# A change to a kernel

A Trainium2 kernel in raw Bass. Each change is traced through the code before it is run; then its result is given, and at the end why.

## The inputs

From the reference program:

~~~python
D_MODEL = 2048
BATCH = 1
SEQ = 256
DEPTH = 1
GRID_W = 64
N_META = 16
EPS = 1e-6
NEG_INF = -1e30
NA_HEADS = 8
NA_HEAD_DIM = 128
NA_WIN_ROWS = 8
NA_WIN_COLS = 16
NA_COL_BLOCK = 16
NA_KEY_COLS = NA_COL_BLOCK + NA_WIN_COLS
MLA_HEADS = 8
MLA_Q_RANK = 512
MLA_KV_RANK = 256
MLA_NOPE_DIM = 128
MLA_ROPE_DIM = 64
MLA_V_DIM = 128
MLA_QK_DIM = MLA_NOPE_DIM + MLA_ROPE_DIM
ROPE_THETA = 10000.0
Q_BLOCK = 128
D_FF = 5632
CONV_W = 3
NA_WIDTH = NA_HEADS * NA_HEAD_DIM
MLA_WIDTH = MLA_HEADS * MLA_V_DIM
D_MIX = NA_WIDTH + MLA_WIDTH
IN_COLS = 3 * NA_WIDTH + MLA_Q_RANK + MLA_KV_RANK + MLA_ROPE_DIM
IN_SPLITS = [NA_WIDTH, 2 * NA_WIDTH, 3 * NA_WIDTH, 3 * NA_WIDTH + MLA_Q_RANK, 3 * NA_WIDTH + MLA_Q_RANK + MLA_KV_RANK]
HEAD_DIM = 128
MOBA_HEADS = 8
MOBA_BLOCK = 256
MOBA_TOPK = 3
MOBA_Q_CHUNK = 32
SB_HEADS = 8
SB_Q_BLOCK = 128
POOL_WINDOWS = (2, 4, 8, 16)
POOL_GROUPS = len(POOL_WINDOWS)
POOL_GROUP = 256
POOL_WIDTH = POOL_GROUP * POOL_GROUPS
N_BRANCH = 3
def setup_inputs(seed=0):
    out = dict(first_inputs(seed))
    for name, value in second_inputs(seed + 1).items():
        if name != "x":
            out[name + "_2"] = value
    return out
def setup_inputs(seed=0):
    import zlib
    import numpy as np
    out = dict(_drawn_inputs(seed))
    spreads = {}
    factors = {'conv_b': 8.0,
     'norm_mix_2': 6.208,
     'norm_ffn_2': 17.829,
     'pool_scale_2': 8.0,
     'norm_final_2': 7.919,
     'rel_bias_2': 4.884}
    for name, (base, spread) in spreads.items():
        noise = np.random.default_rng([zlib.crc32(name.encode()), seed]).standard_normal(out[name].shape)
        drawn = base * np.exp(spread * noise) if base else spread * noise
        out[name] = __import__('jax').numpy.asarray(drawn.astype(out[name].dtype))
    for name, factor in factors.items():
        out[name] = (out[name] * factor).astype(out[name].dtype)
    return out
~~~

## The kernel

This version passes the check below. Parts that the changes do not touch are left out, as marked.

~~~python
from contextlib import ExitStack
import numpy as np
import concourse.bass as bass
from concourse import mybir
F32 = mybir.dt.float32
F32R = mybir.dt.float32r
ACT = mybir.ActivationFunctionType
ALU = mybir.AluOpType
AX_X = mybir.AxisListType.X
P = 128
D = 2048
DB = D // P
META = 16
SEQ = 256
L = META + SEQ
Q0 = META - 2
NQ = L - Q0
QT = 3
QR = NQ // QT
# ... lines 20 to 23 left out
HEADS = 8
# ... lines 25 to 33 left out
ROPE = 64
# ... lines 35 to 40 left out
GC = 512
CE = 1024
RING = 4
WARM = 7
AHEAD = 2
CD = DB // 2
CF = FFB // 2
# ... lines 48 to 56 left out
    def past(self, chunks, groups):
        return At(self.n + chunks, self.g + groups)
# ... lines 59 to 62 left out
def chunks_behind(at, j=0):
    return at.n + j if isinstance(at, At) else at.i * at.chunks + (at.first.n + j)
def groups_behind(at, per, j=0):
# ... lines 66 to 70 left out
def slot_of(at, j):
    return (at.n + j if isinstance(at, At) else at.first.n + j) % RING
# ... lines 73 to 76 left out
def build(nc, hT, wts, vecs, ident, ones, tril, triu, cos_sin, na_bias, relT, onehot,
# ... lines 78 to 80 left out
    with ExitStack() as ctx:
        def sb(name, shape, dt=F32):
            return ctx.enter_context(nc.sbuf_tensor(name, shape, dt))
        def sem(name):
            return ctx.enter_context(nc.semaphore(name))
        h = sb("h", [P, DB, L])
        xh = sb("xh", [P, DB, L], F32R)
        xl = sb("xl", [P, DB, L], F32R)
        raw = sb("raw", [P, RING, CE])
        whi = sb("whi", [P, RING, CE], F32R)
        wlo = sb("wlo", [P, RING, CE], F32R)
        vec = sb("vec", [P, NVEC])
        ident_s = sb("ident_s", [P, P])
        ones_s = sb("ones_s", [P, P])
        rstd = sb("rstd", [P, L])
# ... lines 96 to 98 left out
        small = sb("small", [P, 4, 3])
# ... lines 100 to 105 left out
        def at(name, offset, shape, dt=F32):
            return nc.alloc_sbuf_tensor_at(name, shape, dt, offset=arena + offset)
# ... lines 108 to 123 left out
        sq2 = at("sq2", T0, [P, 2, L])
        qn = at("qn", T0 + 2176, [P, L])
        kn = at("kn", T0 + 3264, [P, L])
        qr = at("qr", T0 + 4352, [P, L])
        kr = at("kr", T0 + 5440, [P, L])
        vc = at("vc", T0 + 6528, [P, L])
        vt = at("vt", T0 + 7616, [P, 3, P])
        sx = at("sx", T0 + 9152, [P, 3, L])
        pt = at("pt", T0 + 12416, [P, 3, NQ])
        sqr = at("sqr", T0 + 12416, [ROPE, L])
# ... lines 134 to 136 left out
        mq = at("mq", T0, [P, 3, SEQ])
# ... lines 138 to 141 left out
        osq_na = at("osq_na", 38080, [P, NQ])
        spare = quads[:].rearrange("p a e n -> p (a e n)")
        sx_na = spare[:, 0:3 * L].rearrange("p (t n) -> p t n", t=3)
        pt_na = spare[:, 3 * L:3 * (L + NQ)].rearrange("p (t n) -> p t n", t=3)
        vt_na = spare[:, 3 * (L + NQ):3 * (L + NQ + P)].rearrange("p (t n) -> p t n", t=3)
        small_na = spare[:, 3 * (L + NQ + P):3 * (L + NQ + P) + 12].rearrange("p (k t) -> p k t", k=4)
        ss_na = rs_a
        dist = quad_a[0:HEADS].rearrange("p e n -> p (e n)")[:, 0:DISTS + 1]
        onehot_s = at("onehot_s", T0 + 2048, [BUCKETS, DISTS + 1])
        neg_s = at("neg_s", T0 + 4096, [HEADS, DISTS + 1])
        relT_s = at("relT_s", T0 + 6144, [BUCKETS, HEADS])
        bias = at("bias", 26112, [P, 3, NA_WIDE])
        bias2 = at("bias2", T0 + 4352, [P, 2, SEQ])
        acth = at("acth", 0, [P, FFB, SEQ], F32R)
        actl = at("actl", FFB * SEQ * 4, [P, FFB, SEQ], F32R)
        qkvu = at("qkvu", 0, [P, 56, SEQ])
        yah = at("yah", 57344, [P, HEADS, SEQ], F32R)
        yal = at("yal", 65536, [P, HEADS, SEQ], F32R)
        ph = at("ph", 0, [P, HEADS, SEQ], F32R)
        pl = at("pl", 8192, [P, HEADS, SEQ], F32R)
        pool_a = at("pool_a", 6 * 1024, [P, 2, SEQ])
        pool_b = at("pool_b", 14 * 1024, [P, 2, SEQ])
        SBN = 3 * P
        sbz = at("sbz", 16384, [P, SBN])
        sbl = at("sbl", 17920, [P, SBN])
        sbs = at("sbs", 19456, [P, SBN])
        sbsl = at("sbsl", 19456, [P, SBN], F32R)
        sbv = at("sbv", 20992, [P, 2, P])
# ... lines 170 to 172 left out
        invc = sb("invc", [P, 4, META])
# ... lines 174 to 181 left out
        acc = ctx.enter_context(nc.psum_tensor("acc", [P, 4, 512], F32))
        aux = ctx.enter_context(nc.psum_tensor("aux", [P, 4, 512], F32))
        cos_s, sin_s, kpe, kpe_sq = (tab[:, k, :] for k in range(4))
        kpe_g = quad_b[0:ROPE, 3, :]
        raw_landed = [sem(f"raw_landed{s}") for s in range(RING)]
        hi_ready, lo_ready = sem("hi_ready"), sem("lo_ready")
        chunk_used = sem("chunk_used")
        block_done = sem("block_done")
        bank_free = sem("bank_free")
        vec_landed, consts_landed, eps_ready = sem("vec_landed"), sem("consts_landed"), sem("eps_ready")
        h_half_landed = sem("h_half_landed")
        h_landed = [sem(f"h_landed{q}") for q in range(4)]
        warm_ready = sem("warm_ready")
        cq_scaled = sem("cq_scaled")
        xh_ready = sem("xh_ready")
        sq_ready, sq_used = sem("sq_ready"), sem("sq_used")
        x_ready = sem("x_ready")
        ss_ready, ss_sum, rs_ready = sem("ss_ready"), sem("ss_sum"), sem("rs_ready")
        lat_hi, lat_ready, lat_sum, lat_rs = sem("lat_hi"), sem("lat_ready"), sem("lat_sum"), sem("lat_rs")
        lat_added = sem("lat_added")
        silu_in, silu_out = sem("silu_in"), sem("silu_out")
        act_hi, act_ready = sem("act_hi"), sem("act_ready")
        bias_landed, bias_free = sem("bias_landed"), sem("bias_free")
        dist_landed, dist_sum, dist_ready, dist_stored = (
            sem("dist_landed"), sem("dist_sum"), sem("dist_ready"), sem("dist_stored"))
        tables_landed = sem("tables_landed")
        pool_step, pool_ready = sem("pool_step"), sem("pool_ready")
        tri_ready = sem("tri_ready")
        yb_hi, gate_out = sem("yb_hi"), sem("gate_out")
        m_sum, m_hi, m_ready = sem("m_sum"), sem("m_hi"), sem("m_ready")
        hg_ready, out_ready, stored = sem("hg_ready"), sem("out_ready"), sem("stored")
        STEPS = ("sqn", "sq", "sqa", "vc", "sums", "rs", "qk", "vtp", "vt", "scores", "sx", "exp", "p", "pt", "ptc", "ptd", "pv", "out", "done")
        S = {k: {s: sem(f"{k}_{s}") for s in STEPS} for k in ("na", "mla", "moba")}
        SB = {s: sem(f"sb_{s}") for s in ("copy", "z", "v", "zs", "ln", "sp", "sh", "sl", "cum", "u", "exp", "a", "pv", "out", "done")}
        class Att:
            def __init__(self, kind, rows, tiles, keys, key_rows, scale, sx, pt, vt, osq, small, ss, windows=None):
                self.sx, self.pt, self.vt, self.osq, self.small, self.ss = sx, pt, vt, osq, small, ss
                self.kind, self.rows, self.tiles, self.keys, self.scale = kind, rows, tiles, keys, scale
                self.nq = rows * tiles
                windows = windows or [(0, (t + 1) * rows if kind == "moba" else keys) for t in range(tiles)]
                last = max(end for _, end in windows)
                self.kt = [(k // key_rows, k, min(key_rows, last - k)) for k in range(0, last, key_rows)]
# ... lines 224 to 226 left out
                self.kt_of = [[(kt, k - a, min(nk, b - k)) for kt, k, nk in self.kt if a <= k < b] for a, b in windows]
# ... lines 228 to 234 left out
        MOBA = Att("moba", P, SEQ // P, SEQ, P, float(P) ** -0.5, sx, pt, vt, osq, small, ss)
# ... lines 236 to 243 left out
        AT_DOWN = AT_FFN.past(11 * 2 * CD, 22)
        AT_IN2 = AT_DOWN.past(4 * CF, 4)
# ... lines 246 to 266 left out
        def flat(ap):
            return ap.rearrange("p e n -> p (e n)")
        block = ctx.enter_context(nc.Block())
        @block.sync
        def _(sp):
            def load(n, slot):
                sp.dma_start(raw[:, slot, :], wts[bass.ds(n, 1)].rearrange("c p f -> p (c f)"))\
                    .then_inc(raw_landed[slot], 16)
# ... lines 275 to 289 left out
            sp.wait_ge(lo_ready, 1)
# ... lines 291 to 293 left out
            sp.wait_ge(lo_ready, 2)
            load(5, 1)
            sp.wait_ge(lo_ready, 3)
# ... lines 297 to 299 left out
            sp.wait_ge(lo_ready, 4)
            load(7, 3)
            with sp.Fori(2, NCH // RING) as i:
                for s in range(RING):
                    sp.wait_ge(lo_ready, i * RING + (s + 1 - RING))
# ... lines 305 to 310 left out
        def _(pool):
# ... lines 312 to 319 left out
            pool.wait_ge(chunk_used, AT_QKV.n)
# ... lines 321 to 326 left out
            pool.wait_ge(chunk_used, AT_IN2.n + 1)
# ... lines 328 to 334 left out
            pool.wait_ge(MOBA.s["done"], HEADS + 1)
            pool.dma_start(tril_s[:], tril).then_inc(tables_landed, 16)
            pool.wait_ge(bank_free, 4 + 4 * AT_MERGEA.g)
# ... lines 338 to 362 left out
        def _(act):
            def high_part(at, j):
                j += AHEAD
                act.wait_ge(raw_landed[slot_of(at, j)], loads_of_slot(at, j) * 16)
                if not (isinstance(at, At) and at.n + j < RING):
                    act.wait_ge(chunk_used, chunks_behind(at, j - RING + 1))
                act.activation(whi[:, slot_of(at, j), :], raw[:, slot_of(at, j), :], ACT.Copy).then_inc(hi_ready, 1)
# ... lines 370 to 372 left out
            def inv_rms(dst, src, n_features, wait, wait_n, done):
                act.wait_ge(wait, wait_n)
                act.activation(dst, src, ACT.Ln, scale=1.0 / n_features, bias=eps_s[:, 0:1])
                act.drain()
                act.activation(dst, dst, ACT.Exp, scale=-0.5).then_inc(done, 1)
            def residual(at, b0, gain, cols, dst_cols, chunks, first=0, ahead=False):
# ... lines 379 to 381 left out
                for ob in range(4):
                    act.wait_ge(bank_free, groups_behind(at, 4, 4 + ob + 1))
# ... lines 384 to 398 left out
            def copy_transposed(a, hd):
                act.wait_ge(a.s["pt"], hd + 1)
                r = a.kt[0][2]
                if a is not MOBA:
                    act.activation(a.pt[0:r, 0:2, 0:a.nq], aux[0:r, 0:2, 0:a.nq], ACT.Copy).then_inc(a.s["ptc"], 1)
# ... lines 404 to 407 left out
            def copy_values_transposed(a):
                r, r2 = a.kt[0][2], a.kt[2][2]
                act.activation(flat(a.vt[0:r, 0:2, :]), aux[0:r, 3, 0:2 * P], ACT.Copy)
                act.activation(a.vt[0:r2, 2, :], aux[0:r2, 3, 2 * P:3 * P], ACT.Copy).then_inc(a.s["vt"], 1)
            def outputs(a, hd, dst, gain):
# ... lines 413 to 419 left out
                act.activation(a.osq[:], aux[:, 3, 0:NQ], ACT.Square).then_inc(a.s["out"], 1)
            def mla_squares(hd):
                act.activation(sq2[:, 0, :], flat(qnope[:, bass.ds(hd, 1), :]), ACT.Square)
                act.activation(sq2[:, 1, :], flat(knope[:, bass.ds(hd, 1), :]), ACT.Square).then_inc(MLA.s["sqn"], 1)
                act.activation(vc[:], flat(vmla[:, bass.ds(hd, 1), :]), ACT.Copy)
            def mla_rope_squares(hd):
                act.activation(sqr[:], flat(qrope[:, bass.ds(hd, 1), :]), ACT.Square)
                act.activation(qg[:], flat(qrope[:, bass.ds(hd, 1), :]), ACT.Copy,
                               scale=vec[0:ROPE, VEC["q_rope_g"]:VEC["q_rope_g"] + 1]).then_inc(MLA.s["sq"], 1)
            def na_squares(hd):
                act.wait_ge(bank_free, 4 + 4 * (AT_QKV.g + 3 * (hd // 4) + 2))
                act.activation(sq2_na[:], qkv[:, 0:2 * HEADS, :].rearrange("p (s e) n -> p s e n", e=HEADS)
                               [:, :, hd, :], ACT.Square).then_inc(NA.s["sq"], 1)
            def na_values(hd):
                act.wait_ge(bank_free, 4 + 4 * (AT_QKV.g + 3 * (hd // 4) + 3))
                v = qkv[:, 2 * HEADS + hd, :]
                act.activation(in_columns(vc_na[:, META:L]), by_column(v[:, META:L]), ACT.Copy)
                act.activation(both_ends(vc_na[:]), twice(v[:, 0:META]), ACT.Copy).then_inc(NA.s["vc"], 1)
# ... lines 438 to 456 left out
            for ob in range(4):
                if ob < 3:
                    act.wait_ge(block_done, ob + 1)
                else:
                    act.wait_ge(chunk_used, CD)
                act.activation(quad_a[:, ob, Q0:L], acc[:, ob, 0:NQ], ACT.Copy).then_inc(bank_free, 1)
            high_part(AT_CKV, 0)
            inv_rms(rstd[:], aux[:, 3, 0:L], D, ss_sum, 1, rs_ready)
            def latent(at, k0, blocks, gain, c0):
                act.wait_ge(bank_free, groups_behind(at, 4, 4 + 4))
# ... lines 467 to 472 left out
            latent(AT_CQ, 0, CQB, VEC["cq_g"], Q0).then_inc(lat_hi, 1)
# ... lines 474 to 486 left out
            act.wait_ge(bank_free, 4 + 4 * AT_QKV.g)
# ... lines 488 to 550 left out
            act.drain()
            act.activation(rs_a[:, 0:2], osq_na[:, 0:2], ACT.Exp, scale=-0.5)
            act.activation(by_column(rs_a[:, 2:NQ]), in_columns(osq_na[:, 2:NQ]), ACT.Exp, scale=-0.5).then_inc(rs_ready, 1)
# ... lines 554 to 560 left out
            def ffn(start, turn0, k, before_silu):
                def turn(at, i, first):
# ... lines 563 to 567 left out
                    act.wait_ge(bank_free, groups_behind(at, 4, 4 + 8))
                    act.activation(acth[:, bass.ds(i * 4, 4), :], quad_a[:, :, 0:SEQ], ACT.Copy).then_inc(act_hi, 1)
                turn(start, 0, True)
                with act.Fori(1, 11) as i:
# ... lines 572 to 574 left out
            with act.Fori(0, 2) as i:
                for k in range(2):
                    residual(shifted(Turn(AT_DOWN, i, 2 * CF, 2), k * CF, k), i * 8 + 4 * k, "mix2_g", slice(META, L),
                             slice(0, SEQ), CF, 1, True)
            act.preload_act_table_set(LN_EXP)
            norm_in_first_group(AT_IN2, 5, 1)
            with act.Fori(1, 6) as i:
                high_parts(Turn(AT_IN2, i, CD, 1), CD)
            act.wait_ge(bank_free, 4 + 4 * AT_IN2S.g)
            with act.Fori(0, HEADS) as i:
                at = Turn(AT_IN2S, i, CD, 1)
                act.activation(mq[:], qkvu[:, 0:3 * HEADS, :].rearrange("p (s e) n -> p s e n", e=HEADS)
                               [:, :, bass.ds(i, 1), :].rearrange("p s e n -> p s (e n)"), ACT.Copy)\
                    .then_inc(MOBA.s["qk"], 1)
                for j in range(CD):
                    high_part(at, j)
                    if j == 0:
                        act.wait_ge(MOBA.s["scores"], i + 1)
                        act.activation(flat(vt[:, 0:2, :]), aux[:, 3, 0:2 * P], ACT.Copy).then_inc(MOBA.s["vt"], 1)
                    elif j == 1:
                        exponentials(MOBA, i)
                    elif j == 3:
                        copy_transposed(MOBA, i)
                    elif j == 5:
                        act.wait_ge(MOBA.s["pv"], i + 1)
                        act.activation(flat(yah[:, bass.ds(i, 1), :]), aux[:, 3, 0:SEQ], ACT.Copy).then_inc(MOBA.s["out"], 1)
            def gate(at):
                act.wait_ge(bank_free, groups_behind(at, 4, 4 + 4))
                act.activation(quad_a[:, :, 0:SEQ], quad_a[:, :, 0:SEQ], ACT.Sigmoid).then_inc(gate_out, 1)
            act.wait_ge(MOBA.s["done"], HEADS + 1)
            act.wait_ge(tables_landed, 48)
            act.activation(ones_r[:], ones_s[:], ACT.Copy)
            act.activation(tril_r[:], tril_s[:], ACT.Copy).then_inc(tri_ready, 1)
            with act.Fori(0, 4) as i:
                at = Turn(AT_MERGEA, i, CD + CH, 2)
                for j in range(CD + CH):
                    hd, step = i * 2 + j // 6, j % 6
                    if step == 0:
                        act.activation(sbkv[:], qkvu[:, 4 * HEADS:6 * HEADS, :].rearrange("p (s e) n -> p s e n", e=HEADS)
# ... lines 614 to 616 left out
                    if step == 0:
                        act.wait_ge(SB["z"], hd + 1)
                        act.activation(flat(sbv[:]), aux[:, 1, 0:2 * P], ACT.Copy).then_inc(SB["v"], 1)
                        act.wait_ge(SB["zs"], hd + 1)
                        act.activation(sbl[:], sbz[:], ACT.Abs)
                        act.drain()
                        act.activation(sbl[:], sbl[:], ACT.Exp, scale=-1.0)
                        act.drain()
# ... lines 625 to 628 left out
                    elif step == 5:
                        act.wait_ge(SB["pv"], hd + 1)
                        act.activation(flat(ych[:, bass.ds(hd, 1), :]), aux[:, 3, 0:SEQ], ACT.Copy).then_inc(SB["out"], 1)
                    if j == CD - 1:
                        gate(at)
                    if j in (1, CD):
                        act.wait_ge(SB["sp"], hd + 1)
                        act.activation(sbsh[:], sbs[:], ACT.Copy).then_inc(SB["sh"], 1)
                    if j == CD:
                        act.preload_act_table_set(LN_EXP)
            for g in range(2):
                high_parts(AT_POOL.past(g, g), 1)
                for ob in range(4):
                    if ob < 3:
                        act.wait_ge(block_done, 3 * (AT_POOL.g + g) + ob + 1)
                    else:
                        act.wait_ge(chunk_used, AT_POOL.n + g + 1)
# ... lines 646 to 651 left out
            for i in range(4):
# ... lines 653 to 659 left out
                act.activation(mh[:, 4 * i:4 * i + 4, :], msum[:, 4 * i:4 * i + 4, :], ACT.Copy).then_inc(m_hi, 1)
# ... lines 661 to 668 left out
            for k in range(3):
                residual(AT_DOWN2.past(k * CF, k), 4 * k, None, slice(META, L), None, CF, min(k, 1), True)
                act.drain()
# ... lines 672 to 676 left out
            for ob in range(4):
                act.wait_ge(bank_free, groups_behind(at, 4, 4 + ob + 1))
                act.activation(quad_b[:, ob, 0:SEQ], h[:, DB - 4 + ob, META:L], ACT.Square).then_inc(sq_ready, 1)
# ... lines 680 to 683 left out
        def _(dve):
            def low_part(at, j):
                j += AHEAD
                dve.wait_ge(hi_ready, chunks_behind(at, j + 1))
                dve.tensor_tensor(wlo[:, slot_of(at, j), :], raw[:, slot_of(at, j), :],
                                  whi[:, slot_of(at, j), :].bitcast(F32), ALU.subtract).then_inc(lo_ready, 1)
            def low_parts(at, count, first=0):
                for j in range(first, count):
                    low_part(at, j)
            def wait_block(at, chunks, ob):
                if ob < 3:
                    dve.wait_ge(block_done, groups_behind(at, 3, ob + 1))
                else:
                    dve.wait_ge(chunk_used, chunks_behind(at, chunks))
            def times_rms(at, chunks, dst, cols, scale=None, rows=P):
                scale = rstd if scale is None else scale
                n = cols.stop - cols.start
                for ob in range(4):
                    wait_block(at, chunks, ob)
                    dve.tensor_tensor(dst(ob), acc[0:rows, ob, 0:n], scale[0:rows, cols], ALU.mult)\
                        .then_inc(bank_free, 1)
            def add_squares(n):
                for half in (2, 1):
                    dve.tensor_tensor(quad_b[:, 0:half, 0:n], quad_b[:, 0:half, 0:n], quad_b[:, half:2 * half, 0:n], ALU.add)
                    dve.drain()
                return dve.tensor_tensor(ss[:, L - n:L], ss[:, L - n:L], quad_b[:, 0, 0:n], ALU.add)
            def residual(at, b0, chunks, gain, cols, dst_cols, xh0, sq0, scale=None, first=0, ahead=False):
                low_parts(at, chunks, first)
                n = cols.stop - cols.start
                for ob in range(4):
                    wait_block(at, chunks, ob)
                    src = acc[:, ob, 0:n]
                    if scale is not None:
                        dve.tensor_tensor(quad_a[:, ob, 0:n], src, scale[:, 0:n], ALU.mult)
                        dve.drain()
                        src = quad_a[:, ob, 0:n]
                    hb = flat(h[:, bass.ds(b0 + ob, 1), cols])
                    dve.tensor_tensor(hb, src, hb, ALU.add).then_inc(bank_free, 1)
# ... lines 722 to 735 left out
            def scaled_scores(a, hd, bias=None, bias_ready=None):
                R, T, K = a.rows, a.tiles, a.keys
                dve.wait_ge(a.s["scores"], hd + 1)
                if bias is None:
                    dve.tensor_reduce(a.small[0:R, 3, 0:T], aux[0:R, 0:T, 0:K], AX_X, ALU.max, negate=True)
                    dve.drain()
# ... lines 742 to 749 left out
                dve.drain()
# ... lines 751 to 753 left out
            def probabilities(a, hd):
# ... lines 755 to 757 left out
                dve.drain()
# ... lines 759 to 766 left out
            def outputs(a, hd, hi, lo, gain):
# ... lines 768 to 777 left out
                dve.tensor_tensor(a.ss[:, Q0:L], a.ss[:, Q0:L], a.osq[:], ALU.add).then_inc(a.s["done"], 1)
            def rotated(dst, src):
                dve.drain()
                dve.tensor_tensor(dst[0:ROPE // 2], src[ROPE // 2:ROPE], sin_s[ROPE // 2:ROPE], ALU.mult)
                dve.tensor_tensor(dst[ROPE // 2:ROPE], src[0:ROPE // 2], sin_s[0:ROPE // 2], ALU.mult)
                dve.drain()
                dve.tensor_tensor(src, src, cos_s, ALU.mult)
                dve.drain()
                dve.tensor_tensor(dst, dst, src, ALU.add)
            def add_key_rope_squares(hd):
                dve.wait_ge(MLA.s["sqn"], hd + 1)
                dve.tensor_tensor(sq2[0:ROPE, 1, :], sq2[0:ROPE, 1, :], kpe_sq, ALU.add)
            def add_query_rope_squares(hd):
                dve.wait_ge(MLA.s["sq"], hd + 1)
                dve.tensor_tensor(sq2[0:ROPE, 0, :], sq2[0:ROPE, 0, :], sqr[:], ALU.add).then_inc(MLA.s["sqa"], 1)
            def mla_normed(hd):
                dve.wait_ge(MLA.s["rs"], hd + 1)
                dve.scalar_tensor_tensor(qn[:, 0:NQ], flat(qnope[:, bass.ds(hd, 1), Q0:L]),
                                         vec[:, VEC["q_nope_g"]:VEC["q_nope_g"] + 1], sq2[:, 0, Q0:L],
                                         ALU.mult, ALU.mult)
                dve.scalar_tensor_tensor(kn[:], flat(knope[:, bass.ds(hd, 1), :]),
                                         vec[:, VEC["k_nope_g"]:VEC["k_nope_g"] + 1], sq2[:, 1, :],
                                         ALU.mult, ALU.mult)
                for half in (slice(0, ROPE), slice(ROPE, P)):
                    dve.tensor_tensor(kr[half], kpe, sq2[0:ROPE, 1, :], ALU.mult)
                dve.drain()
                dve.tensor_tensor(qr[ROPE:P, QR:2 * QR], sqr[:, Q0 + QR:Q0 + 2 * QR], sq2[0:ROPE, 0, Q0 + QR:Q0 + 2 * QR], ALU.mult)
                dve.tensor_tensor(qr[0:ROPE, 0:NQ], sqr[:, Q0:L], sq2[0:ROPE, 0, Q0:L], ALU.mult)\
                    .then_inc(MLA.s["qk"], 1)
            def na_normed(hd):
                dve.wait_ge(NA.s["rs"], hd + 1)
                q, k, rq, rk = qkv[:, hd, :], qkv[:, HEADS + hd, :], sq2_na[:, 0, :], sq2_na[:, 1, :]
                gq, gk = (vec[:, VEC[g]:VEC[g] + 1] for g in ("na_q_g", "na_k_g"))
                dve.scalar_tensor_tensor(qn_na[:, 0:2], q[:, Q0:META], gq, rq[:, Q0:META], ALU.mult, ALU.mult)
                dve.scalar_tensor_tensor(in_columns(qn_na[:, 2:NQ]), by_column(q[:, META:L]), gq, by_column(rq[:, META:L]),
                                         ALU.mult, ALU.mult)
                dve.scalar_tensor_tensor(both_ends(kn_na[:]), twice(k[:, 0:META]), gk, twice(rk[:, 0:META]),
                                         ALU.mult, ALU.mult)
                dve.scalar_tensor_tensor(in_columns(kn_na[:, META:L]), by_column(k[:, META:L]), gk, by_column(rk[:, META:L]),
# ... lines 817 to 820 left out
            for q in (qnope[:, :, 0:Q0], qrope[:, :, 0:Q0], qkv[:, 0:HEADS, 0:Q0]):
                dve.memset(q, 0.0)
            dve.drain()
            dve.sem_inc(bank_free, 4)
# ... lines 825 to 847 left out
            dve.wait_ge(rs_ready, 1)
# ... lines 849 to 861 left out
            dve.drain()
            dve.tensor_tensor(quad_b[:, 0, Q0:L], quad_b[:, 0, Q0:L], quad_b[:, 1, Q0:L], ALU.add).then_inc(lat_added, 1)
            low_parts(AT_CKV, CD, 4)
            for k in range(CKVB):
                wait_block(AT_CKV, CD, k)
                dve.tensor_tensor(quad_a[:, k, :], acc[:, k, 0:L], rstd[:], ALU.mult).then_inc(bank_free, 1)
            wait_block(AT_CKV, CD, 3)
            dve.tensor_tensor(kpe, acc[0:ROPE, 2, 0:L], rstd[0:ROPE, :], ALU.mult).then_inc(bank_free, 2)
# ... lines 870 to 876 left out
            for g in range(3):
# ... lines 878 to 890 left out
                for ob in range(4):
                    wait_block(at, 2, ob)
                    dve.tensor_tensor(qrope[:, 2 * ob, Q0:L], acc[0:ROPE, ob, 0:NQ], rs_a[0:ROPE, Q0:L], ALU.mult)
                    dve.tensor_tensor(qrope[:, 2 * ob + 1, Q0:L], acc[ROPE:P, ob, 0:NQ], rs_a[ROPE:P, Q0:L], ALU.mult)\
                        .then_inc(bank_free, 1)
# ... lines 896 to 904 left out
            for j in range(6 * CD):
                hd, step = j // 6, j % 6
                na = hd - 4
                def evict_group():
                    if j % CD == CD - 1:
                        half, part = divmod(j // CD, 3)
# ... lines 911 to 958 left out
            def add_to_h(hd):
                dve.drain()
                hq = h[:, 4 * (hd - 4):4 * (hd - 3), Q0:L]
                dve.tensor_tensor(hq, hq, oq[:], ALU.add)
            for hd in range(4, HEADS):
                at = AT_OUTB.past((hd - 4) * CH, hd - 4)
                if hd == 4:
                    outputs(MLA, HEADS - 1, mixbh, mixbl, VEC["out_g"] + HEADS)
                    dve.drain()
# ... lines 968 to 979 left out
                if hd == 4:
                    dve.wait_ge(rs_ready, 2)
                    dve.memset(ss[:], 0.0)
                for ob in range(4):
                    wait_block(at, CH, ob)
                    dve.tensor_tensor(oq[:, ob, :], acc[:, ob, 0:NQ], rs_b[:, 0:NQ], ALU.mult).then_inc(bank_free, 1)
            outputs(NA, HEADS - 1, mixah, mixal, VEC["out_g"])
            add_to_h(HEADS - 1)
            dve.drain()
            dve.sem_inc(ss_ready, 1)
            low_parts(AT_OUTA, 2)
            dve.wait_ge(rs_ready, 3)
# ... lines 992 to 996 left out
            def ffn(start, turn0, k, conv):
                c0 = Q0 if conv else META
                nt = L - c0
                def turn(at, i, done=0):
                    low_parts(at, CD, done)
                    dve.wait_ge(rs_ready, k)
                    times_rms(at, CD, lambda ob: (quad_a if conv else quad_b)[:, ob, 0:nt], slice(c0, L))
                    dve.drain()
                    if conv:
                        for tap in range(3):
                            low_part(shifted(at, CD, 1), tap)
                            if tap:
                                dve.drain()
# ... lines 1010 to 1027 left out
                    dve.drain()
                    for ob in range(4):
                        wait_block(at, CD, ob)
                        dve.tensor_tensor(quad_a[:, ob, 0:SEQ], acc[:, ob, 0:SEQ], quad_b[:, ob, 0:SEQ], ALU.mult)\
                            .then_inc(bank_free, 1)
# ... lines 1033 to 1036 left out
                with dve.Fori(1, 11) as i:
                    turn(Turn(start, i, 2 * CD, 2), i)
                dve.memset(ss[:], 0.0)
            ffn(AT_FFN, 0, 4, True)
            low_part(AT_DOWN, 0)
            with dve.Fori(0, 2) as i:
                for k in range(2):
                    residual(shifted(Turn(AT_DOWN, i, 2 * CF, 2), k * CF, k), i * 8 + 4 * k, CF, "mix2_g",
                             slice(META, L), slice(0, SEQ), lambda b: i * 8 + (2 * DB + 4 * k + b), i * 2 + (9 + k), None, 1, True)
            low_parts(AT_IN2, CD, 1)
            dve.wait_ge(rs_ready, 5)
            times_rms(AT_IN2, CD, lambda ob: qkvu[:, ob, :], slice(META, L))
            dve.memset(ss[:], 0.0)
            with dve.Fori(1, 6) as i:
                at = Turn(AT_IN2, i, CD, 1)
                low_parts(at, CD)
                times_rms(at, CD, lambda ob: flat(qkvu[:, bass.ds(i * 4 + ob, 1), :]), slice(META, L))
            with dve.Fori(0, HEADS) as i:
                at = Turn(AT_IN2S, i, CD, 1)
                for j in range(CD):
                    low_part(at, j)
                    if j == 0:
                        scaled_scores(MOBA, i, bias2, (bias_landed, i * MOBA_LOADS + (16 * NA_DMAS * HEADS + MOBA_LOADS)))
                    elif j == 2:
                        probabilities(MOBA, i)
                    elif j == 5:
                        dve.wait_ge(MOBA.s["out"], i + 1)
                        dve.tensor_tensor(flat(yal[:, bass.ds(i, 1), :]), aux[:, 3, 0:SEQ],
                                          flat(yah[:, bass.ds(i, 1), :]).bitcast(F32), ALU.subtract)\
                            .then_inc(MOBA.s["done"], 1)
                times_rms(at, CD, lambda ob: flat(qkvu[:, bass.ds(i * 4 + (3 * HEADS + ob), 1), :]), slice(META, L))
            def gates(at):
                times_rms(at, CD, lambda ob: quad_a[:, ob, 0:SEQ], slice(META, L))
            def branch(at, i, gate_n, dst):
                dve.wait_ge(gate_out, gate_n)
                for ob in range(4):
                    wait_block(at, CH, ob)
                    dve.tensor_tensor(dst(ob), acc[:, ob, 0:SEQ], quad_a[:, ob, 0:SEQ], ALU.mult).then_inc(bank_free, 1)
# ... lines 1075 to 1080 left out
            with dve.Fori(0, 4) as i:
                start = Turn(AT_MERGEA, i, CD + CH, 2)
                for j in range(CD + CH):
# ... lines 1084 to 1093 left out
                    elif step == 1:
                        dve.wait_ge(SB["ln"], hd + 1)
                        dve.scalar_tensor_tensor(sbs[:], sbz[:], 0.0, sbl[:], ALU.max, ALU.add)
                        dve.drain()
# ... lines 1098 to 1101 left out
                        dve.drain()
# ... lines 1103 to 1110 left out
                    elif step == 5:
                        dve.wait_ge(SB["out"], hd + 1)
                        dve.tensor_tensor(flat(ycl[:, bass.ds(hd, 1), :]), aux[:, 3, 0:SEQ],
                                          flat(ych[:, bass.ds(hd, 1), :]).bitcast(F32), ALU.subtract).then_inc(SB["done"], 1)
            for g in range(2):
                low_parts(AT_POOL.past(g, g), 1)
                for ob in range(4):
                    dve.wait_ge(yb_hi, 4 * g + ob + 1)
                    k = VEC["pool_scale"] + 4 * g + ob
                    dve.scalar_tensor_tensor(ybl[:, 4 * g + ob, :], acc[:, ob, 0:SEQ], vec[:, k:k + 1],
                                             ybh[:, 4 * g + ob, :].bitcast(F32), ALU.mult, ALU.subtract)\
                        .then_inc(bank_free, 1)
            low_part(AT_MERGE, 0)
            with dve.Fori(0, 4) as i:
                for b in range(2):
# ... lines 1126 to 1131 left out
                    dve.drain()
# ... lines 1133 to 1146 left out
            dve.wait_ge(rs_ready, 7)
# ... lines 1148 to 1153 left out
        def _(pe):
            def chunk(at, j, chunks, x_hi, x_lo, n, blocks=4, width=P, row=GC, per_chunk=2, halfway=None):
                slot = slot_of(at, j)
                pe.wait_ge(lo_ready, chunks_behind(at, j + 1))
                for ob in range(blocks):
                    if halfway and ob == 2:
                        halfway()
                    if j == 0:
                        pe.wait_ge(bank_free, groups_behind(at, 4, ob + 1))
                    w = ROPE if blocks < 4 and ob == blocks - 1 else width
                    dst = acc[0:w, ob, 0:n]
                    for t in range(per_chunk):
                        c = t * row + ob * width
                        hi, lo = whi[:, slot, c:c + w], wlo[:, slot, c:c + w]
                        kt = j * per_chunk + t
# ... lines 1169 to 1171 left out
                    if j == chunks - 1 and ob < blocks - 1:
                        last.then_inc(block_done, 1 if ob < blocks - 2 else 5 - blocks)
                last.then_inc(chunk_used, 1)
# ... lines 1175 to 1196 left out
            def weigh_values(a, hd):
# ... lines 1198 to 1200 left out
                if a is NA:
# ... lines 1202 to 1206 left out
                    product(2, NA_KEYS - 2 * P, 2 * QR, NQ, False, True).then_inc(a.s["pv"], 1)
# ... lines 1208 to 1213 left out
            def transpose_values(src, tiles):
                for kt, k, nk in tiles:
                    last = pe.transpose(aux[0:nk, 3, kt * P:kt * P + P], src[:, k:k + nk], ident_s[:])
                return last
# ... lines 1218 to 1225 left out
            def first_chunk(x_hi, x_lo, n):
                pe.wait_ge(hi_ready, 1)
                for ob in range(4):
                    pe.wait_ge(bank_free, ob + 1)
# ... lines 1230 to 1233 left out
                pe.wait_ge(lo_ready, 1)
# ... lines 1235 to 1238 left out
                last.then_inc(chunk_used, 1)
# ... lines 1240 to 1250 left out
            for j in range(CD):
                chunk(AT_CKV, j, CD, x1(xh), x1(xl), L, blocks=3)
                if j == 5:
                    pe.wait_ge(lat_added, 1)
                    pe.wait_ge(rs_ready, 1)
                    pe.matmul(aux[:, 3, Q0:L], ones_s[:], quad_b[:, 0, Q0:L], start=True, stop=True).then_inc(lat_sum, 1)
# ... lines 1257 to 1259 left out
            group(AT_QUP.past(4, 2), 2, xtail(lath), xtail(latl), NQ)
# ... lines 1261 to 1264 left out
            for g in range(4):
                group(AT_KVUP.past(g, g), 1, lambda kt: lath[:, CQB + kt, :], lambda kt: latl[:, CQB + kt, :], L)
            pe.wait_ge(dist_landed, 48)
            pe.matmul(aux[0:HEADS, 0, 0:DISTS + 1], relT_s[:], onehot_s[:], start=True, stop=True).then_inc(dist_sum, 1)
            def mla_sums(hd):
                pe.wait_ge(MLA.s["sqa"], hd + 1)
                pe.wait_ge(MLA.s["done"], hd + 1)
                for k in range(2):
                    pe.matmul(aux[:, k, 0:L], ones_s[:], sq2[:, k, :], start=True, stop=True)
                transpose_values(vc, MLA.kt).then_inc(MLA.s["sums"], 1)
            def mla_scores(hd):
                pe.wait_ge(MLA.s["qk"], hd + 1)
                for t in range(QT):
                    pe.matmul(aux[0:QR, t, 0:L], qn[:, t * QR:(t + 1) * QR], kn[:], start=True, stop=False)
                for t in range(QT):
                    half = slice(0, ROPE) if t % 2 == 0 else slice(ROPE, P)
                    last = pe.matmul(aux[0:QR, t, 0:L], qr[half, t * QR:(t + 1) * QR], kr[half], start=False, stop=True)
                last.then_inc(MLA.s["scores"], 1)
            def na_sums(hd):
                pe.wait_ge(NA.s["sq"], hd + 1)
                for s in range(2):
                    last = pe.matmul(aux[:, s, 0:L], ones_s[:], sq2_na[:, s, :], start=True, stop=True)
                last.then_inc(NA.s["sums"], 1)
            def na_scores(hd):
                pe.wait_ge(NA.s["qk"], hd + 1)
                for t in range(QT):
                    a, n = NA.starts[t], NA.spans[t]
                    last = pe.matmul(aux[0:QR, t, 0:n], qn_na[:, t * QR:(t + 1) * QR], kn_na[:, a:a + n], start=True, stop=True)
                last.then_inc(NA.s["scores"], 1)
            def na_values(hd):
                pe.wait_ge(NA.s["vc"], hd + 1)
                pe.wait_ge(NA.s["done"], hd + 1)
                transpose_values(vc_na, NA.kt).then_inc(NA.s["vtp"], 1)
            for j in range(6 * CD):
                if j // CD % 3 == 0:
                    chunk(AT_QKV.past(j // CD * CD, j // CD), j % CD, CD, xtail(xh), xtail(xl), NQ)
# ... lines 1301 to 1308 left out
                elif step == 1 and na >= 0:
                    pe.wait_ge(MLA.s["rs"], hd + 1)
                    na_scores(na)
                    pe.wait_ge(MLA.s["vt"], hd + 1)
# ... lines 1313 to 1330 left out
            for hd in range(4, HEADS):
# ... lines 1332 to 1336 left out
                for j in range(CH):
# ... lines 1338 to 1343 left out
                    elif j == 2:
                        pe.wait_ge(rs_ready, 2)
                        na_values(hd)
                        transpose_probabilities(NA, hd)
            for j in range(CH):
# ... lines 1349 to 1351 left out
                chunk(AT_OUTA, j, CH, xq(mixah), xq(mixal), NQ)
            with pe.Fori(1, 4) as i:
                group(Turn(AT_OUTA, i, CH, 1), CH, xq(mixah), xq(mixal), NQ)
            def ffn(start, c0, c1, n, x0):
                def turn(at, first):
                    xs = (lambda kt: xh[:, kt, c0:c0 + n], lambda kt: xl[:, kt, c0:c0 + n], n)
                    norm_in_first_group(at, *xs, x0) if first else group(at, CD, *xs)
                    group(shifted(at, CD, 1), CD, lambda kt: xh[:, kt, c1:c1 + SEQ], lambda kt: xl[:, kt, c1:c1 + SEQ],
                          SEQ)
                turn(start, True)
                with pe.Fori(1, 11) as i:
                    turn(Turn(start, i, 2 * CD, 2), False)
            def down(start, a0):
                for k in range(4):
                    group(start.past(k * CF, k), CF, x1(acth), x1(actl), SEQ,
                          waits={0: (act_ready, a0 + 10), CF - 2: (act_ready, a0 + 11)} if k == 0 else {})
            ffn(AT_FFN, Q0, META, NQ, 8)
            down(AT_DOWN, 0)
            norm_in_first_group(AT_IN2, x2(xh), x2(xl), SEQ, 12)
            with pe.Fori(1, 6) as i:
                group(Turn(AT_IN2, i, CD, 1), CD, x2(xh), x2(xl), SEQ)
            with pe.Fori(0, HEADS) as i:
                at = Turn(AT_IN2S, i, CD, 1)
                for j in range(CD):
                    chunk(at, j, CD, x2(xh), x2(xl), SEQ)
                    if j == 0:
                        pe.wait_ge(MOBA.s["qk"], i + 1)
                        pe.wait_ge(MOBA.s["done"], i + 1)
                        for t, n in enumerate(MOBA.spans):
                            pe.matmul(aux[:, t, 0:n], mq[:, 0, t * P:(t + 1) * P], mq[:, 1, 0:n], start=True, stop=True)
                        transpose_values(mq[:, 2, :], MOBA.kt).then_inc(MOBA.s["scores"], 1)
                    elif j == 3:
                        transpose_probabilities(MOBA, i)
                    elif j == 5:
                        weigh_values(MOBA, i)
            pe.wait_ge(tri_ready, 1)
            pe.wait_ge(MOBA.s["done"], HEADS + 1)
            with pe.Fori(0, 4) as i:
                start = Turn(AT_MERGEA, i, CD + CH, 2)
                for j in range(CD + CH):
                    hd, step = i * 2 + j // 6, j % 6
                    def cumulate():
# ... lines 1394 to 1399 left out
                    if j < CD:
                        chunk(start, j, CD, x2(xh), x2(xl), SEQ)
# ... lines 1402 to 1422 left out
            for g in range(2):
                at = AT_POOL.past(g, g)
                slot = slot_of(at, 0)
                pe.wait_ge(lo_ready, at.n + 1)
                for ob in range(4):
                    pe.wait_ge(bank_free, 4 * at.g + ob + 1)
# ... lines 1429 to 1435 left out
                    if ob < 3:
                        last.then_inc(block_done, 1)
                last.then_inc(chunk_used, 1)
# ... lines 1439 to 1456 left out
def _chunks(w, c0, c1, rows=2, width=GC):
# ... lines 1458 to 1464 left out
    one = {k: f[k][0] for k in ("w_in", "w_q_up", "w_kv_up", "w_out", "w_gate", "w_up", "w_down", "w_in_2", "w_pool_2",
                                "w_br_a_2", "w_br_b_2", "w_br_c_2", "w_out_2", "w_gate_2", "w_up_2", "w_down_2")}
# ... lines 1467 to 1541 left out
def _constants():
    f4 = np.float32
    i = np.arange(P)
    half = ROPE // 2
# ... lines 1546 to 1579 left out
~~~

## The check

Each version is built for the chip and then run in the instruction-level simulator with its race detector on. The run must end, and the outputs must be finite and agree with the reference within bounds. A version can fail by a data race, a semaphore race, a deadlock, NaN or inf, wrong values, a read of memory that it has not written, or a refusal by the build. The simulator fills memory that was never written with NaN and refuses most reads of bytes that still belong to an earlier tile.

## Change 1, to the kernel above

~~~diff
--- before.py
+++ after.py
@@ -801,7 +801,7 @@
                 for half in (slice(0, ROPE), slice(ROPE, P)):
                     dve.tensor_tensor(kr[half], kpe, sq2[0:ROPE, 1, :], ALU.mult)
                 dve.drain()
-                dve.tensor_tensor(qr[ROPE:P, QR:2 * QR], sqr[:, Q0 + QR:Q0 + 2 * QR], sq2[0:ROPE, 0, Q0 + QR:Q0 + 2 * QR], ALU.mult)
+                dve.tensor_tensor(qr[ROPE:P, 0:NQ], sqr[:, Q0:L], sq2[0:ROPE, 0, Q0:L], ALU.mult)
                 dve.tensor_tensor(qr[0:ROPE, 0:NQ], sqr[:, Q0:L], sq2[0:ROPE, 0, Q0:L], ALU.mult)\
                     .then_inc(MLA.s["qk"], 1)
             def na_normed(hd):
@@ -1276,9 +1276,10 @@
                 pe.wait_ge(MLA.s["qk"], hd + 1)
                 for t in range(QT):
                     pe.matmul(aux[0:QR, t, 0:L], qn[:, t * QR:(t + 1) * QR], kn[:], start=True, stop=False)
-                for t in range(QT):
-                    half = slice(0, ROPE) if t % 2 == 0 else slice(ROPE, P)
-                    last = pe.matmul(aux[0:QR, t, 0:L], qr[half, t * QR:(t + 1) * QR], kr[half], start=False, stop=True)
+                for n in range(2 * QT):
+                    t, keys = n % QT, slice(n // QT * (L // 2), (n // QT + 1) * (L // 2))
+                    half = slice(0, ROPE) if n % 2 == 0 else slice(ROPE, P)
+                    last = pe.matmul(aux[0:QR, t, keys], qr[half, t * QR:(t + 1) * QR], kr[half, keys], start=False, stop=True)
                 last.then_inc(MLA.s["scores"], 1)
             def na_sums(hd):
                 pe.wait_ge(NA.s["sq"], hd + 1)
~~~

### Trace

1. Hunk 1, `mla_normed` on VectorE: the write to `qr[ROPE:P, ...]` grows from columns `QR:2 * QR` to `0:NQ`. It reads `sqr[:, Q0:L]` and `sq2[0:ROPE, 0, Q0:L]`, and the `MLA.s["qk"]` increment stays on the next instruction. Hunk 2, `mla_scores` on TensorE: three rope matmuls of L columns become six of L // 2 columns. Each accumulates into `aux[0:QR, t, keys]` with the row half taken from `n % 2`. `MLA.s["scores"]` is still incremented on the last one.

2. Sizes. L = 16 + 256 = 272, Q0 = 14, NQ = 258, QR = 86, QT = 3, L // 2 = 136. `aux` is [P, 4, 512] fp32, so each index t is one 2 KiB bank.

3. Shapes in hunk 1. The output is 64 partitions by 258 and both inputs are 64 by 258. `qr` has 272 columns, so it fits. The two SBUF inputs both start at partition 0, the same quadrant, so no new two-quadrant input pair arises. The output at partition 64 was there before the change.

4. Are all bytes of the upper half of `qr` written before the new reads? The new matmuls read `qr[64:128]` for tiles 1, 0 and 2, which is columns 0:258, all covered by the enlarged write. `kr[half]` is written for both halves over all of L by the loop above `dve.drain()`. The increment of `MLA.s["qk"]` is on the lower-half write, later on VectorE's strict FIFO, and PE waits `pe.wait_ge(MLA.s["qk"], hd + 1)`. Those reads are covered.

5. Could the enlarged write overtake a reader in the previous head? The lower write already covers columns 0:NQ of `qr` at the same point, and all old and new matmul readers precede `MLA.s["scores"]`, on which VectorE waits in `scaled_scores` before it goes on to the next head. The wider range adds no unguarded window.

6. Run of the six matmuls, as (n, t, keys, rows): (0, 0, 0:136, 0-63), (1, 1, 0:136, 64-127), (2, 2, 0:136, 0-63), (3, 0, 136:272, 64-127), (4, 1, 136:272, 0-63), (5, 2, 136:272, 64-127). Each (t, keys) pair occurs once and covers all 272 columns. Both halves hold the same rope operands, so the arithmetic is right. The `start=True` matmuls over 0:L set the written bits for every column, and `start=False` adds onto them.

7. Which row tiles now write each bank? Before the change, bank 0 took rows 0-63, bank 1 rows 64-127 and bank 2 rows 0-63, one half tile per bank. Now bank 0 takes n = 0 on rows 0-63 and n = 3 on rows 64-127; bank 1 takes n = 1 on the upper and n = 4 on the lower; bank 2 takes n = 2 on the lower and n = 5 on the upper. Output partitions 0:86 touch the same quadrants each time.

8. Does anything order n = 0 against n = 3? No wait or increment stands between them. The Trainium skill's PSUM page says different row tiles must not access one bank at the same time, that software must synchronise them, and that disjoint columns do not help: such writes into one bank × quadrant raise a collision or give wrong sums. n = 2 shares its row tile with n = 0, but n = 3 is on the other tile and its own predecessor there is n = 1.

9. Does program order suffice? The tensor engine page says matmuls start and complete in program order, yet those on distinct row groups run concurrently, starting about 4 ns apart. The two matmuls between n = 0 and n = 3 narrow the actual overlap: n = 3 follows n = 1 on its tile and cannot start before n = 2. That spacing may keep the streams apart in time, but it is no completion wait before the bank is reused. The pairs n = 1/4 and n = 2/5 have the same shape.

10. Do the full-height matmuls meet the same problem? They use all 128 rows, including whichever half tile comes next, so they share array rows with every rope matmul. This neighbour relation is unchanged.

11. Weighing. Values, coverage, operands and the `qk` handshake hold. The only fault is banks 0 to 2 of `aux` each written from two disjoint row tiles with nothing ordering them, first at n = 3 of head 0. A race detector should report this as a PSUM bank conflict; the remaining doubt is whether the distance of three matmuls counts as order. The forecast is a data race.

Verdict before the run: it fails with a data race (chance of passing: 27 in 100).

### Result

The version failed with a data race.

~~~text
PsumBankConflict: PSUM bank conflict (core 0): PE WRITE(aux) and the earlier PE WRITE(aux) both use PSUM bank 4, partitions 0-31, and nothing orders them: the earlier instruction is PE instruction #668 and engine PE is only synchronized with PE instructions through #616. PSUM collision: two Tensor Engine matmuls from different row tiles (stationary operands at SBUF partitions 0 and 64, tiling mode 64x128) write the same PSUM bank quadrant (partitions 0-85 and 0-85) without ordering. The PE array runs different row tiles of one tiling mode concurrently; on trn2 this is NRT error 1004 (PSUM_COLLISION) at 4 or more fp32 columns per matmul and silently wrong sums at 1-2 columns.
Prior Instruction I-6987 :  PE Matmult out=[dt.float32@aux_set:[[2048, 86], [1, 136]]] in=[dt.float32@kr_68_set:[[272, 64], [1, 136]], dt.float32@qr_67_set:[[272, 64], [1, 86]]] start_tensor_calc=False stop_tensor_calc=True tile_size=(64, 128) tile_position=(0, 0) 
Current Instruction I-6990 :  PE Matmult out=[dt.float32@aux_set+136:[[2048, 86], [1, 136]]] in=[dt.float32@kr_68_set+17544:[[272, 64], [1, 136]], dt.float32@qr_67_set+17408:[[272, 64], [1, 86]]] start_tensor_calc=False stop_tensor_calc=True tile_size=(64, 128) tile_position=(64, 0) 
~~~

## Trying a fix

Step 8 found it: the earlier matmul, PE instruction #668, is n = 0 at tile_position (0, 0); the current one, `aux_set+136` at (64, 0), is n = 3, both in PSUM bank 4. A repair must give each bank one row tile, by choosing `half` from `t`.

~~~diff
--- before.py
+++ after.py
@@ -1279,5 +1279,5 @@
                 for n in range(2 * QT):
                     t, keys = n % QT, slice(n // QT * (L // 2), (n // QT + 1) * (L // 2))
-                    half = slice(0, ROPE) if n % 2 == 0 else slice(ROPE, P)
+                    half = slice(0, ROPE) if t % 2 == 0 else slice(ROPE, P)
                     last = pe.matmul(aux[0:QR, t, keys], qr[half, t * QR:(t + 1) * QR], kr[half, keys], start=False, stop=True)
                 last.then_inc(MLA.s["scores"], 1)
~~~

Both key halves of tiles 0 and 2 now come from rows 0-63, and both of tile 1 from rows 64-127, so no bank has two half-height row tiles. The six matmuls and the enlarged `qr` write stay; the latter covers every column read. The remaining risk is that `stop=True` on the first key half disturbs the second half of the same group, but the columns are disjoint and were all started. A pass is likely. Chance of passing: 93 in 100.

The patched version stopped with an error in the simulator.

~~~text
RuntimeError: I-6990: start=False matmul into aux outside an open accumulation group in that PSUM bank (none started, already stopped, or the data belongs to another group): missing start=True?
~~~

### A second try, on top of the first

The first cause was right and its patch holds: the bank conflict is gone, and the same instruction, I-6990, now shows a fault that it hid. The full-height matmul of tile 0 opens the group in bank 0 of `aux` with `start=True, stop=False` over 0:L. Matmul n = 0 adds columns 0:136 with `stop=True`, which closes the group in the simulator's account of that bank. Then n = 3 adds columns 136:272 with `start=False` and finds no open group. Tiles 1 and 2 would fail alike at n = 4 and n = 5. Change 1 set this off by carrying the constant `stop=True` over to two matmuls per bank. A repair must stop each bank only at its second key half, n from `QT` on; a new `start=True` would overwrite the product of `qn` and `kn`.

~~~diff
--- before.py
+++ after.py
@@ -1280,5 +1280,5 @@
                     t, keys = n % QT, slice(n // QT * (L // 2), (n // QT + 1) * (L // 2))
                     half = slice(0, ROPE) if t % 2 == 0 else slice(ROPE, P)
-                    last = pe.matmul(aux[0:QR, t, keys], qr[half, t * QR:(t + 1) * QR], kr[half, keys], start=False, stop=True)
+                    last = pe.matmul(aux[0:QR, t, keys], qr[half, t * QR:(t + 1) * QR], kr[half, keys], start=False, stop=n >= QT)
                 last.then_inc(MLA.s["scores"], 1)
             def na_sums(hd):
~~~

Each of the three groups now stays open through n = 0, 1, 2 and is closed by n = 3, 4, 5, so every `start=False` matmul meets an open group, and the row tile per bank stays fixed. The new risk is that a stop naming only columns 136:272 leaves 0:136 counted as open when VectorE reads the scores. The message speaks of groups per PSUM bank, which makes that unlikely, so a pass is expected. Chance of passing: 86 in 100.

The patched version passed the check.

The run confirms both patches together; it was not run on a chip. The row-tile patch cures the race; the `stop` patch satisfies the simulator's group account. "A repair must give each bank one row tile" is too strong: a completion wait would also do. Given up is the strict alternation, since n = 2 and n = 3 both use rows 0-63. The wider `qr` write is only partly read, and no run tested it alone.

## Why change 1 failed

The deciding rule is in the message and on the Trainium skill's PSUM page: different row tiles may not write one bank quadrant at the same time, and software must order them. Before the change each bank received a single half-height matmul over `0:L`, so neighbouring tiles alternated halves in different banks. The rule describes real hardware: that page reports error 1004 for such writes at 4 or more columns, and these have 136. Whether n = 0 and n = 3 actually overlap, with two matmuls between them, is not run.

The second fault has its own rule: the simulator wants a `start=False` matmul called as these are inside an open group of its bank, and their `stop=True` closes that group for all columns. By the same page, setting `last_mm` has no observable effect on hardware, so the second patch only quiets the check: the row-tile patch alone removes the fault that a chip could meet.

The trace in hindsight. The forecast was right. Step 7 found the two row tiles per bank, and step 8 decided the case by finding no wait between n = 0 and n = 3. The result settles the doubt of steps 9 and 11: a distance of three matmuls does not count as order for the checker. It does not settle whether the streams overlap in time. Step 5 rests on a `scaled_scores` call for `MLA` that lies in left-out lines; step 11's "head 0" is likely, since the message names no head. Step 11 called the bank conflict "the only fault", but the first try uncovered a second: step 6 checked the written bits and `start=False`, and did not follow `stop=True`, which now came twice per bank.

To carry over. When matmuls that use only some of the array's row groups are split or reordered, list for every PSUM bank the stationary start partitions that write it; two different row tiles of one tiling mode in one bank and quadrant need a completion wait or an explicit drain between them, even for disjoint columns. List the start and stop flags per bank too: for the simulator, a matmul with `start=False`, called as these are, may not follow the stop of its group.
